# Gated linear attention, pooling mixer, MLP, spatial gating and convolutional feed-forward block

A Trainium2 kernel in raw Bass, and a series of changes to it. Each change is traced through the code, then its result is given.

The sync queue streams weight units of 512 columns into a ring of four slots. ScalarE copies each unit to `whi`, VectorE subtracts to get `wlo`, and PE multiplies with both parts into four PSUM `bank` tensors. In the attention phase two halves of four heads go through eight `LEVELS`: GpSimd writes exponent arguments to `arg`, ScalarE exponentiates them in place, VectorE's `operands` fills `kl` and `qe`, PE's `level` writes scores to `mis`, and VectorE's `keep` moves them to `sc`. The slots of `arg`, `kl`, `qe` and the score banks alternate by level. Counting semaphores such as `h_arg`, `h_exp`, `h_ops`, `h_sc` and `h_evac` order the engines. Later phases add normed results to `x` and load `ws` and `bs` for spatial gating.

## The inputs

The reference program's inputs, by name, type and shape:

~~~text
x: float32 [1, 256, 2048]
w_in: float32 [1, 2048, 5120]
pool_w: float32 [1, 4, 256, 256]
pool_b: float32 [1, 4, 256]
pool_scale: float32 [1, 1024]
lb_logits: float32 [2, 1024]
hgrn_norm_w: float32 [1, 1024]
w_out: float32 [1, 2048, 2048]
norm_mix_pre: float32 [1, 2048]
norm_mix_post: float32 [1, 2048]
norm_mlp_pre: float32 [1, 2048]
norm_mlp_post: float32 [1, 2048]
w_mlp_in: float32 [1, 2048, 8192]
w_mlp_out: float32 [1, 8192, 2048]
c_2: float32 [1, 2048]
ctx_2: float32 [1, 256, 2048]
c_ctx_2: float32 [2048]
ada_w_2: float32 [1, 2048, 12288]
ada_b_2: float32 [1, 12288]
norm_g_2: float32 [1, 2, 2048]
ffn_w_up_2: float32 [1, 2048, 11264]
ffn_conv_w_2: float32 [1, 3, 11264]
ffn_conv_b_2: float32 [1, 11264]
ffn_w_down_2: float32 [1, 5632, 2048]
a_w_in_2: float32 [1, 2048, 8192]
a_g_v_2: float32 [1, 4096]
a_w_s_2: float32 [1, 16, 128, 128]
a_b_s_2: float32 [1, 16, 128]
a_w_out_2: float32 [1, 4096, 2048]
b_w_qkv_2: float32 [0, 2048, 6144]
b_rpb_2: float32 [0, 16, 15, 31]
b_w_out_2: float32 [0, 2048, 2048]
c_w_in_2: float32 [0, 2048, 4096]
c_conv_w_2: float32 [0, 4, 2048]
c_conv_b_2: float32 [0, 2048]
c_w_gate_2: float32 [0, 2, 2, 16, 128, 128]
c_b_gate_2: float32 [0, 2, 2, 16, 128]
c_lam_2: float32 [0, 2, 2048]
c_w_out_2: float32 [0, 2048, 2048]
final_g_2: float32 [2048]
~~~

## The kernel

This version passes the check below. Parts that the changes do not touch are left out, as marked.

~~~python
import concourse.bass as bass
from concourse import mybir
from contextlib import ExitStack, contextmanager
F32 = mybir.dt.float32
F32R = mybir.dt.float32r
I32 = mybir.dt.int32
ACT = mybir.ActivationFunctionType
ALU = mybir.AluOpType
AX = mybir.AxisListType
P = 128
T = 256
D = 2048
KT = D // P
NC = 512
MT = NC // P
UK = 2
UW = UK * NC
RING = 4
GU = KT // UK
EPS = 1e-6
HEADS = 8
HD = 128
POOLT = 8
WINDOWS = (2, 4, 8, 16)
PAD = 16
LEVELS = (128, 64, 32, 16, 8, 4, 2, 1)
FF1 = 8192
FF2T = 5632 // P
AV = 4096
G_IN = 0
G_OUT = 10
G_MLP = 14
G_AV = G_MLP + 32
G_AU = G_AV + 8
G_FF = G_AU + 16
G_FT = G_FF + 24
G_DT = G_FT + 6
DTU = 6
UNITS = GU * G_DT + 4 * DTU
ADA_PER_GROUP = 4
ADA_GROUPS = 48
ADA_PER_VEC = 32
H_A, H_F = 16, 24
class Count:
    def __init__(self, sem):
        self.sem, self.done, self.off = sem, 0, 0
    def value(self):
        return self.off + self.done
    @contextmanager
    def loop(self, i, trips, per):
        off, done = self.off, self.done
        self.off = off + i * per
        yield
        assert self.done - done == per, (self.done - done, per)
        self.off, self.done = off, done + trips * per
def build(nc, xT, wstream, astream, cT, adab, gains, cwp, gvp, bsp, wsT, poolw, poolp, lbl, masks, corr, out):
    ctx = ExitStack()
    with ctx:
        slab = ctx.enter_context(nc.sbuf_tensor("slab", [P, 212800 // 4], F32))
        base = nc.sbuf_base - 212800 if isinstance(nc.sbuf_base, int) else nc.sbuf_base() - 212800
        at = [base]
        def region(size):
            o = at[0]
            at[0] += size
            assert at[0] <= base + 212800, at[0] - base
            return o
        def place(name, offset, shape, dt=F32):
            return nc.alloc_sbuf_tensor_at(name, shape, dt, offset=offset)
        sem = lambda n: ctx.enter_context(nc.semaphore(n))
        KB = 1024
# ... lines 71 to 106 left out
        PW = PAD + T
# ... lines 108 to 115 left out
        NM = 7 * 64 + P
# ... lines 117 to 136 left out
        bank = [ctx.enter_context(nc.psum_tensor(f"bank{i}", [P, NC], F32)) for i in range(4)]
        mis = [ctx.enter_context(nc.psum_tensor(f"mis{i}", [P, NC], F32)) for i in range(4)]
# ... lines 139 to 173 left out
        h_exp = sem("h_exp")
        h_ops = sem("h_ops")
        h_sc = sem("h_sc")
        h_evac = sem("h_evac")
        h_o = sem("h_o")
        h_oc = sem("h_oc")
        p_d = sem("p_d")
        p_mm = sem("p_mm")
        h_gs = sem("h_gs")
        h_og = sem("h_og")
        h_sq = sem("h_sq")
        h_ss = sem("h_ss")
        h_va = sem("h_va")
        h_sd = sem("h_sd")
        silu_e = sem("silu_e")
        lb_s = sem("lb_s")
        cst = sem("cst")
        out_ready = sem("out_ready")
        dve_step = sem("dve_step")
        act_step = sem("act_step")
        ms_ready = sem("ms_ready")
        x_sum = sem("x_sum")
        term_ready = sem("term_ready")
        lg_sum = sem("lg_sum")
        ssv_ready = sem("ssv_ready")
        var_v = sem("var_v")
        sd_v = sem("sd_v")
        def half_level(hf, l):
            return hf * (len(LEVELS) + 1) + l
        def two_before(hf, l):
            if l >= 2:
                return half_level(hf, l - 2)
            return half_level(0, len(LEVELS) - 2 + l) if hf else None
        block = ctx.enter_context(nc.Block())
        def halves(ap, m):
            return ap.rearrange("p (n s m) -> p n s m", s=2, m=m)
        @block.sync
        def _(sp):
            def unit(n, slot):
                if not (isinstance(n, int) and n < RING):
                    sp.wait_ge(lo_ready, n - RING + 1)
                sp.dma_start(raw[:, slot, :], wstream[bass.ds(n, 1), :, :].rearrange("o p w -> p (o w)")
                             ).then_inc(raw_arrived[slot], 16)
            def ada(k, slot, wait=True):
                if wait:
                    sp.wait_ge(ada_used, k - 1)
                sp.dma_start(aring[:, slot, :], astream[bass.ds(k, 1), :, :].rearrange("o p w -> p (o w)")
                             ).then_inc(ada_arrived[slot], 16)
            def group(n, k=None, first=False):
                for i in range(GU):
                    unit(n + i, i % RING)
                    if k is not None and i < ADA_PER_GROUP:
                        ada(k + i, i % 2, wait=not (first and i < 2))
            for i in range(4):
                sp.dma_start(x[:, 4 * i:4 * i + 4, :], xT[:, 4 * i:4 * i + 4, :]).then_inc(x_arrived[i], 16)
            for dst, src in ((gain, gains), (cw, cwp), (gv, gvp), (ab, adab), (cf, cT)):
                sp.dma_start(dst[:], src).then_inc(par_arrived, 16)
            for i in range(RING):
                unit(i, i)
            for dst, src in ((pw, poolw), (pp, poolp), (lb2, lbl), (mk, masks), (cor, corr)):
                sp.dma_start(dst[:], src).then_inc(mix_arrived, 16)
            with sp.Fori(0, G_MLP) as g:
                group(g * GU + RING)
            sp.wait_ge(mix_lo, 8)
            group(G_MLP * GU + RING, 0, first=True)
            with sp.Fori(1, 32) as g:
                group(g * GU + (G_MLP * GU + RING), g * ADA_PER_GROUP)
            sp.wait_ge(x_sum, 16)
            sp.dma_start(ws[:], wsT).then_inc(ws_arrived, 16)
            sp.dma_start(bs[:], bsp.rearrange("(o g) q -> o g q", o=1).to_broadcast([P, 16, P])
                         ).then_inc(ws_arrived, 16)
            with sp.Fori(32, ADA_GROUPS) as g:
                group(g * GU + (G_MLP * GU + RING), g * ADA_PER_GROUP)
            with sp.Fori(G_MLP + ADA_GROUPS, G_DT) as g:
                group(g * GU + RING)
            for n in range(G_DT * GU + RING, UNITS):
                unit(n, n % RING)
            sp.wait_ge(out_ready, 1)
            sp.dma_start(out, acc[:, :, :]).then_inc(out_sent, 16)
            sp.wait_ge(out_sent, 16)
        @block.tensor
        def _(pe):
            def feature_unit(src, kt0, n, slot, first, last, pb, wait=None):
                if wait is not None:
                    pe.wait_ge(*wait)
                pe.wait_ge(lo_ready, n + 1)
                for k in range(UK):
                    for m in range(MT):
# ... lines 262 to 265 left out
                        sp_ = last and k == UK - 1
                        pe.matmul(o, whi[:, slot, c], h, start=st, stop=False, skip_group_check=True)
                        pe.matmul(o, whi[:, slot, c], l, start=False, stop=False, skip_group_check=True)
                        mm = pe.matmul(o, wlo[:, slot, c], h, start=False, stop=sp_, skip_group_check=True)
                mm.then_inc(unit_used, 1)
            def token_unit(kt0, n, slot, first, last, pb, wait=None):
                if wait is not None:
                    pe.wait_ge(*wait)
                pe.wait_ge(lo_ready, n + 1)
                for k in range(UK):
                    c = slice(k * NC, (k + 1) * NC)
                    for b in range(2):
# ... lines 278 to 281 left out
                        pe.matmul(o, l, whi[:, slot, c], start=False, stop=False)
                        mm = pe.matmul(o, h, wlo[:, slot, c], start=False, stop=last and k == UK - 1)
                mm.then_inc(unit_used, 1)
            def group(j, src, pb, n=None, wait=None, token=False, units=GU, s0=0, between=None):
                n = j * GU if n is None else n
                if not (isinstance(j, int) and j < 2):
                    pe.wait_ge(bank_free, j * 2 - 2)
                for u in range(units):
                    w = wait(u) if wait else None
                    if token:
                        token_unit(UK * u, n + u, (s0 + u) % RING, u == 0, u == units - 1, pb, w)
                    else:
                        feature_unit(src, UK * u, n + u, (s0 + u) % RING, u == 0, u == units - 1, pb, w)
                    if between:
                        between(u)
            def stats(s, first=0, last=8):
                for i in range(first, last):
                    pe.wait_ge(sq_ready, 8 * s + i + 1)
                    pe.matmul(mis[2][:, :], inv[:, :], t0[:, i % 2, :], start=i == 0, stop=i == 7
                              ).then_inc(sq_used, 1)
            def stats_between(s, g):
                def between(u):
                    if g and u in (3, 4):
                        stats(s, 2 * g - 5 + u, 2 * g - 4 + u)
                return between
            def ada_reduce(m):
                def between(u):
                    if u == 4:
                        pe.wait_ge(ada_used, m * ADA_PER_VEC + ADA_PER_VEC)
                    if u >= 4:
                        for c in range(4 * (u - 4), 4 * (u - 3)):
                            mm = pe.matmul(mis[3][:, c:c + 1], aacc[:, c * P:(c + 1) * P], one[:, :],
                                           start=True, stop=True)
                    if u == GU - 1:
                        mm.then_inc(ada_sum, 1)
                return between
            def level(hf, l):
                i = l % 2
                b = mis[i]
                pe.wait_ge(h_ops, hf * 8 + l + 1)
                if two_before(hf, l) is not None:
                    pe.wait_ge(h_evac, two_before(hf, l) + 1)
                if LEVELS[l] == 128:
                    for h in range(4):
                        mm = pe.matmul(b[:, h * P:(h + 1) * P], kl[:, i, h * T:h * T + P],
                                       qe[:, i, h * P:(h + 1) * P], start=True, stop=True)
                else:
                    for s in range(8):
                        h, tt = s // 2, s % 2
                        mm = pe.matmul(b[:, s * 64:(s + 1) * 64],
                                       kl[:, i, h * T + tt * P:h * T + (tt + 1) * P],
                                       qe[:, i, s * 64:(s + 1) * 64], start=True, stop=True)
                mm.then_inc(h_sc, 1)
            def diagonal(hf):
                pe.wait_ge(lg_sum, hf + 1)
                if hf:
                    pe.wait_ge(h_evac, half_level(0, len(LEVELS)) + 1)
                for s in range(8):
                    h, tt = s // 2, s % 2
                    mm = pe.matmul(mis[2 + tt][:, h * P:(h + 1) * P], kk[:, h * T + tt * P:h * T + (tt + 1) * P],
                                   qq[:, 4 * hf + h, tt * P:(tt + 1) * P], start=True, stop=True)
                mm.then_inc(h_sc, 1)
            def weigh(hf):
                pe.wait_ge(h_evac, half_level(hf, len(LEVELS)) + 1)
                pe.wait_ge(bank_free, 12)
                if hf == 0:
                    pe.wait_ge(h_evac, half_level(1, len(LEVELS)) + 1)
                for h in range(4):
                    hh = 4 * hf + h
                    b = mis[hh // 2]
                    o = (hh % 2) * T
                    v = [vv[:, c, hh * P:(hh + 1) * P] for c in range(2)]
                    pe.matmul(b[:, o:o + P], v[0], sc[:, hf, 0, h, :], start=True, stop=True)
                    pe.matmul(b[:, o + P:o + T], v[0], sc[:, hf, 2, h, :], start=True, stop=False)
                    mm = pe.matmul(b[:, o + P:o + T], v[1], sc[:, hf, 1, h, :], start=False, stop=True)
                mm.then_inc(h_o, 1)
            def pool():
                pe.wait_ge(p_d, 1)
                pe.wait_ge(h_oc, 2)
                for e in range(POOLT):
                    for k in range(2):
                        mm = pe.matmul(mis[e // 2][:, (e % 2) * T:(e % 2 + 1) * T],
                                       pw[:, 2 * (e // 2) + k, (e % 2) * P:(e % 2 + 1) * P],
                                       uu[:, 2 * (e // 2) + k, PAD:], start=k == 0, stop=k == 1)
                mm.then_inc(p_mm, 1)
            def head_stats(hf):
                pe.wait_ge(h_sq, hf + 1)
                pe.wait_ge(mix_t, 4)
                for i in range(2 * hf, 2 * hf + 2):
                    mm = pe.matmul(mis[i][:, :], inv[:, :], sq8[:, 2 * i:2 * i + 2, :], start=True, stop=True)
                mm.then_inc(h_ss, 1)
            pe.wait_ge(cst, 1)
            stats(0)
# ... lines 375 to 393 left out
                def between(u, g=g):
                    if g == 0 and u == 1:
                        head_stats(1)
                    stats_between(1, g)(u)
# ... lines 398 to 405 left out
                    def between(u, g=g):
                        if g == 3:
                            ada_reduce(q)(u)
                        if last:
                            stats_between(3, g)(u)
# ... lines 411 to 417 left out
            with pe.Fori(0, 3) as p:
                for a in range(2):
                    group(p * 2 + (G_AV + a), xs, 2 * a, wait=xs0(2), token=True)
            for a in range(2):
                group(G_AV + 6 + a, xs, 2 * a, wait=xs0(2), token=True, between=ada_reduce(4) if a else None)
            def spatial(g):
                pe.wait_ge(vs_ready, g + 1)
                pe.wait_ge(hid_lo, g * 2 + (2 + 2 * H_A))
                for t in range(MT):
# ... lines 427 to 430 left out
                    if t % 2:
                        mm.then_inc(mixs_ready, 1)
            pe.wait_ge(ws_arrived, 32)
            for half in range(2):
# ... lines 435 to 459 left out
        def _(act):
            step = Count(act_step)
            def link(ins):
                ins.then_inc(act_step, 1)
                step.done += 1
                act.wait_ge(act_step, step.value())
            def split(n, slot):
                act.wait_ge(raw_arrived[slot], rounds(n, slot))
                if not (isinstance(n, int) and n < RING):
                    act.wait_ge(unit_used, n - RING + 1)
                act.activation(whi[:, slot, :], raw[:, slot, :], ACT.Copy).then_inc(hi_ready, 1)
            def rounds(n, slot):
                return 16 * (n // RING + 1) if isinstance(n, int) else (n - slot) * 4 + 16
# ... lines 473 to 492 left out
            def root(s):
                act.wait_ge(var_ready, s + 1)
                act.activation(ssa[:, :], ssb[:, :], ACT.Sqrt).then_inc(sd_ready, 1)
            def group_squares(s, src, j, g):
                squares(s, src, 2 * g, 2 * g + 2, ready=lambda i: (bank_free, 2 * j + 1 + i % 2))
            def split_xs(z, first=0, last=8):
                for i in range(first, last):
                    act.wait_ge(nt_ready, 8 * z + i + 1)
                    act.activation(xs[:, 2 * i:2 * i + 2, 0:T], t1[:, i % 2, :], ACT.Copy).then_inc(xs_hi, 1)
            def copy_out(dst, j, n, units=GU):
                act.wait_ge(unit_used, n + units)
                for b in range(2):
                    act.activation(dst(b), bank[2 * (j % 2) + b][:, :], ACT.Copy).then_inc(bank_free, 1)
# ... lines 506 to 540 left out
            def gate(j, a, pair, h):
                conv(j, a, pair, 0, h)
                for b in range(2):
                    act.wait_ge(bank_free, j * 2 + (b + 1))
                    act.activation(gt[:, 2 * b:2 * b + 2, :], zt[:, 2 * b:2 * b + 2, :], ACT.Sigmoid
                                   ).then_inc(sg_ready, 1)
            def value(j, a, pair, h, tile):
                conv(j, a, pair, FF2T, h)
                for b in range(2):
                    act.wait_ge(prod_ready, pair * 2 + (b + 1 + 16))
                    act.activation(hs[:, bass.ds(tile + 2 * b, 2), 0:T], t1[:, b, :], ACT.Copy).then_inc(hid_hi, 1)
            def prep(hf):
                act.wait_ge(bank_free, 4 * hf + 4)
                if hf:
                    act.wait_ge(h_ff, 1)
                act.activation(sgf[:, :], fg[:, 4 * hf:4 * hf + 4, :], ACT.Sigmoid).then_inc(h_sg, 1)
                act.wait_ge(h_ff, hf + 1)
                if hf:
                    act.wait_ge(lg_sum, 1)
                act.activation(lgf[:, :], fft[:, :], ACT.Ln).then_inc(h_ln, 1)
            def exps(hf, l):
                i = l
                act.wait_ge(h_arg, hf * 8 + l + 1)
                act.activation(arg[:, i % 2, :, :], arg[:, i % 2, :, :], ACT.Exp).then_inc(h_exp, 1)
            act.wait_ge(cst, 1)
            squares(0, x, ready=lambda i: (x_arrived[i // 2], 16))
            split(0, 0)
            split(1, 1)
            root(0)
            split_xs(0, 0, 1)
            split(2, 2)
            split_xs(0, 1, 2)
            split(3, 3)
            split_xs(0, 2)
            act.wait_ge(par_arrived, 16 * 5)
            act.activation(sc_c[:, :], cf[:, :], ACT.Sigmoid).then_inc(silu_e, 1)
            act.wait_ge(lb_s, 1)
# ... lines 578 to 583 left out
            def gate_heads(hf):
                h4 = slice(4 * hf, 4 * hf + 4)
                act.wait_ge(bank_free, 2 * (8 + hf) + 2)
                act.activation(fg[:, h4, :], fg[:, h4, :], ACT.Sigmoid).then_inc(h_gs, 1)
                act.wait_ge(h_og, hf + 1)
                act.activation(sq8[:, h4, :], oo[:, h4, :], ACT.Square).then_inc(h_sq, 1)
            def root_heads(hf):
                h4 = slice(4 * hf, 4 * hf + 4)
                act.wait_ge(h_va, hf + 1)
                act.activation(sq8[:, h4, :], sq8[:, h4, :], ACT.Sqrt).then_inc(h_sd, 1)
            def mix_half(lo, hi):
                for i in range(lo, hi):
                    act.wait_ge(mix_t, i + 1)
                    src = mixf if i < 4 else oo
                    i4 = i % 4
                    act.activation(hs[:, 2 * i:2 * i + 2, 0:T], src[:, 2 * i4:2 * i4 + 2, :], ACT.Copy
                                   ).then_inc(mix_hi, 1)
            for j in range(G_OUT):
                def after(i, j=j):
                    for hf, j0 in ((0, 2), (1, 4)):
                        l = (j - j0) * 8 + i
                        if l == 0:
                            prep(hf)
                        if 1 <= l <= len(LEVELS):
                            exps(hf, l - 1)
                    if (j, i) == (6, 3):
# ... lines 610 to 633 left out
                def after(i, g=g):
                    if (g, i) == (0, 1):
                        root_heads(1)
                    if (g, i) == (0, 2):
                        mix_half(6, 8)
                def evac(j=G_OUT + g, g=g):
                    copy_out(lambda b: acc[:, 4 * g + 2 * b:4 * g + 2 * b + 2, :], j, j * GU)
                    group_squares(1, acc, j, g)
# ... lines 642 to 662 left out
            root(3)
            squares(4, x, ready=lambda i: (x_sum, i + 9))
            root(4)
            split_xs(2)
# ... lines 667 to 673 left out
            for half in range(2):
# ... lines 675 to 679 left out
                if half:
                    for g in range(4):
                        j = G_AU + 12 + g
                        body(j * GU, lambda: group_squares(5, x, j, g))
                else:
                    with act.Fori(0, 2) as p:
                        for a in range(2):
# ... lines 687 to 689 left out
            with act.Fori(0, 2) as c:
                with act.Fori(0, 4) as p:
                    j = c * 12 + p * 2 + G_FF
                    pair = c * 4 + p
                    body(j * GU, lambda: gate(j, 0, pair, pair + H_F), late=True)
                    body((j + 1) * GU, lambda: value(j + 1, 1, pair, pair + H_F, p * 4), late=True)
                with act.Fori(0, 2) as p:
                    for a in range(2):
                        body((c * 12 + p * 2 + (G_FF + 8 + a)) * GU, lambda: None)
            with act.Fori(0, 3) as p:
                j = p * 2 + G_FT
                body(j * GU, lambda: gate(j, 0, p + 8, p + (H_F + 8)), late=True)
                body((j + 1) * GU, lambda: value(j + 1, 1, p + 8, p + (H_F + 8), p * 4), late=True)
            for g in range(4):
                body(G_DT * GU + g * DTU, lambda: group_squares(6, x, G_DT + g, g), units=DTU, s0=2 * (g % 2))
            root(6)
        @block.gpsimd
        def _(pool):
            def args(hf, l):
                i, m = l, LEVELS[l]
                n = 4 * T // (2 * m)
                if hf * 8 + l >= 2:
                    pool.wait_ge(h_ops, hf * 8 + l - 1)
                v = halves(bb[:, :], m)
                end = v[:, :, 0, m - 1:m].to_broadcast([P, n, m])
                o = arg[:, i % 2, :, :].rearrange("p s (n m) -> p s n m", m=m)
                pool.tensor_tensor(o[:, 0], end, v[:, :, 0, :], ALU.subtract)
                if m == 128:
                    pool.tensor_copy(o[:, 1], v[:, :, 1, :]).then_inc(h_arg, 1)
                else:
                    pool.tensor_tensor(o[:, 1], v[:, :, 1, :], end, ALU.subtract).then_inc(h_arg, 1)
            for hf in range(2):
                pool.wait_ge(lg_sum, hf + 1)
                for l in range(len(LEVELS)):
                    args(hf, l)
        @block.vector
        def _(dve):
            step = Count(dve_step)
            adas = Count(ada_used)
            def link(ins):
                ins.then_inc(dve_step, 1)
                step.done += 1
                dve.wait_ge(dve_step, step.value())
            def split(n, slot):
                dve.wait_ge(hi_ready, n + 1)
                dve.tensor_tensor(wlo[:, slot, :], raw[:, slot, :], whi[:, slot, :].bitcast(F32), ALU.subtract
                                  ).then_inc(lo_ready, 1)
            def ada(k, slot, kt, half):
                dve.wait_ge(ada_arrived[slot], (k - slot) * 8 + 16)
                a = aacc[:, half * UW:(half + 1) * UW]
                dve.wait_ge(ada_used, k)
                dve.scalar_tensor_tensor(out=a, in0=aring[:, slot, :], scalar=sc_c[:, bass.ds(kt, 1)], in1=a,
                                         op0=ALU.mult, op1=ALU.add).then_inc(ada_used, 1)
            def body(n, evac, units=GU, s0=0, after=None, k=None, kt=None, pre=None, late=False):
                if pre:
                    pre()
                for i in range(units):
                    if i == units - 1 and not late:
                        evac()
                    if isinstance(n, int) and n + RING + i >= UNITS:
                        continue
                    split(n + RING + i, (s0 + i) % RING)
                    if k is not None and i < ADA_PER_GROUP:
                        ada(k + i, i % 2, kt + i // 2, i % 2)
                    if after:
# ... lines 755 to 757 left out
            def ada_take(m):
                dve.wait_ge(ada_sum, m + 1)
                dve.tensor_tensor(mod[:, bass.ds(m, 1), :], mis[3][:, 0:KT], ab[:, bass.ds(m, 1), :], ALU.add)
                link(dve.memset(aacc[:, :], 0.0))
            def mean(s):
                dve.wait_ge(sq_used, 8 * s + 8)
                link(dve.tensor_copy(ssa[:, :], mis[2][:, 0:T]))
                dve.scalar_tensor_tensor(out=ssb[:, :], in0=mis[2][:, T:2 * T], scalar=EPS, in1=ssa[:, :],
                                         op0=ALU.add, op1=ALU.add).then_inc(var_ready, 1)
            def invert(s):
                dve.wait_ge(sd_ready, s + 1)
                link(dve.reciprocal(rstd[:, :], ssa[:, :]))
            def root(s):
                mean(s)
                invert(s)
            def normed_into_x(v, g):
                for i in range(9):
                    if i < 8:
                        for t in range(2 * i, 2 * i + 2):
                            ins = dve.scalar_tensor_tensor(out=acc[:, t, :], in0=acc[:, t, :],
                                                           scalar=gain[:, g, t:t + 1], in1=rstd[:, :],
                                                           op0=ALU.mult, op1=ALU.mult)
                        ins.then_inc(term_ready, 1)
                    if i >= 1:
                        c = slice(2 * i - 2, 2 * i)
                        dve.wait_ge(term_ready, 8 * v + i)
                        dve.tensor_tensor(x[:, c, :], x[:, c, :], acc[:, c, :], ALU.add).then_inc(x_sum, 1)
            def make_xs(z, gn, shift=None, meanwhile=None):
                def normed(i):
                    if i >= 2:
                        dve.wait_ge(xs_lo, 8 * z + i - 1)
                    for m in range(2):
                        ins = dve.scalar_tensor_tensor(out=t1[:, i % 2, m * T:(m + 1) * T], in0=x[:, 2 * i + m, :],
                                                       scalar=gn[:, 2 * i + m:2 * i + m + 1], in1=rstd[:, :],
                                                       op0=ALU.mult, op1=ALU.mult)
                    if shift is not None:
                        link(ins)
                        for m in range(2):
                            tt = t1[:, i % 2, m * T:(m + 1) * T]
                            ins = dve.tensor_scalar(tt, tt, shift[:, 2 * i + m:2 * i + m + 1], None, ALU.add)
                    ins.then_inc(nt_ready, 1)
                normed(0)
                for i in range(8):
                    if i < 7:
                        normed(i + 1)
                    dve.wait_ge(xs_hi, 8 * z + i + 1)
                    dve.tensor_tensor(xs[:, 2 * i:2 * i + 2, T:2 * T], t1[:, i % 2, :].rearrange("p (a t) -> p a t", a=2),
                                      xs[:, 2 * i:2 * i + 2, 0:T].bitcast(F32), ALU.subtract).then_inc(xs_lo, 1)
                    if meanwhile:
                        meanwhile(i)
            def hidden_lo(h, tile, b):
                dve.wait_ge(hid_hi, h * 2 + (b + 1))
                dve.tensor_tensor(hs[:, bass.ds(tile + 2 * b, 2), T:2 * T], t1[:, b, :].rearrange("p (a t) -> p a t", a=2),
                                  hs[:, bass.ds(tile + 2 * b, 2), 0:T].bitcast(F32), ALU.subtract).then_inc(hid_lo, 1)
            def add_up(j, a, tile):
                dve.wait_ge(unit_used, j * GU + GU)
                for b in range(2):
                    o = acc[:, bass.ds(tile + 2 * b, 2), :]
                    dve.tensor_tensor(o, bank[2 * a + b][:, :].rearrange("p (a t) -> p a t", a=2), o, ALU.add
                                      ).then_inc(bank_free, 1)
# ... lines 818 to 826 left out
            def scaled_v(g):
                for b in range(2):
                    ins = dve.tensor_scalar(vs[:, b, :], vtok[:, b, bass.ds(g * NC, NC)], rv[:, b:b + 1], None, ALU.mult)
                ins.then_inc(vs_ready, 1)
# ... lines 831 to 844 left out
            def conv(j, a, pair, off):
                for b in range(2):
                    dve.wait_ge(zt_ready, pair * 4 + (b + 1 + (2 if off else 0)))
                    for tap in (0, 2):
                        for m in range(2):
                            tile = pair * 4 + (off + 2 * b + m)
                            o = zt[:, 2 * b + m, 1:T] if tap == 0 else zt[:, 2 * b + m, 0:T - 1]
                            s = m * T + (0 if tap == 0 else 1)
                            ins = dve.scalar_tensor_tensor(out=o, in0=bank[2 * a + b][:, s:s + T - 1],
                                                           scalar=cw[:, bass.ds(tile, 1), tap], in1=o,
# ... lines 855 to 872 left out
            def prep(hf):
                dve.wait_ge(h_sg, hf + 1)
                if hf:
                    dve.wait_ge(h_arg, len(LEVELS))
                    dve.wait_ge(h_sc, len(LEVELS) + 1)
                link(dve.tensor_scalar(kk[:, :], sgf[:, :], -1.0, 1.0, ALU.mult, ALU.add))
                for h in range(4):
                    hh, c = 4 * hf + h, slice(h * T, (h + 1) * T)
                    ins = dve.tensor_scalar(fft[:, c], sgf[:, c], oml[:, hh:hh + 1], lbt[:, hh:hh + 1], ALU.mult, ALU.add)
                ins.then_inc(h_ff, 1)
                for h in range(4):
                    hh, c = 4 * hf + h, slice(h * T, (h + 1) * T)
                    ins = dve.tensor_scalar(kk[:, c], kk[:, c], oml[:, hh:hh + 1], None, ALU.mult)
                link(ins)
                dve.wait_ge(h_ln, hf + 1)
                for s in range(8):
                    c = slice(s * P, (s + 1) * P)
                    ins = dve.tensor_tensor_scan(bb[:, c], ones128, lgf[:, c], 0.0, ALU.mult, ALU.add)
                ins.then_inc(lg_sum, 1)
            def operands(hf, l):
                i, m = l, LEVELS[l]
                dve.wait_ge(h_exp, hf * 8 + l + 1)
                if two_before(hf, l) is not None:
                    dve.wait_ge(h_sc, two_before(hf, l) + 1)
                e = arg[:, i % 2, :, :].rearrange("p s (n m) -> p s n m", m=m)
                dve.tensor_tensor(halves(kl[:, i % 2, :], m)[:, :, 0, :], halves(kk[:, :], m)[:, :, 0, :], e[:, 0], ALU.mult)
                qh = qq[:, 4 * hf:4 * hf + 4, :].rearrange("p h t -> p (h t)")
                dve.tensor_tensor(qe[:, i % 2, :].rearrange("p (n m) -> p n m", m=m), halves(qh, m)[:, :, 1, :], e[:, 1],
                                  ALU.mult).then_inc(h_ops, 1)
            def keep(hf, l):
                i = half_level(hf, l)
                dve.wait_ge(h_sc, i + 1)
                if l >= 2:
                    dve.wait_ge(h_evac, i)
                if l == len(LEVELS):
                    for tt in range(2):
                        ins = dve.copy_predicated(sc[:, hf, tt, :, :],
                                                  mk[:, NM - P:].rearrange("p (o t) -> p o t", o=1).to_broadcast([P, 4, P]),
                                                  mis[2 + tt][:, :].rearrange("p (h t) -> p h t", h=4))
                    ins.then_inc(h_evac, 1)
                    return
                m, b = LEVELS[l], mis[l % 2]
                if m == 128:
                    dve.tensor_copy(sc[:, hf, 2, :, :], b[:, :].rearrange("p (h t) -> p h t", h=4)).then_inc(h_evac, 1)
                    return
                mask = mk[:, (l - 1) * 64:l * 64].rearrange("p (n m) -> p n m", m=m)
                n = 64 // m
                for tt in range(2):
                    for h in range(4):
                        o = halves(sc[:, hf, tt, h, :], m)[:, :, 1, :]
                        d = b[:, (2 * h + tt) * 64:(2 * h + tt + 1) * 64].rearrange("p (n m) -> p n m", m=m)
                        ins = dve.copy_predicated(o, mask, d)
                ins.then_inc(h_evac, 1)
            def pooled():
                dve.wait_ge(bank_free, 16)
                link(dve.tensor_tensor(sa[:, :, 1:], uu[:, :, 1:], uu[:, :, :PW - 1], ALU.add))
                link(dve.tensor_tensor(sb_[:, 2:, 3:], sa[:, 2:, 3:], sa[:, 2:, 1:PW - 2], ALU.add))
# ... lines 930 to 942 left out
            def mix_lower(i):
                src = mixf if i < 4 else oo
                i4 = i % 4
                dve.wait_ge(mix_hi, i + 1)
                dve.tensor_tensor(hs[:, 2 * i:2 * i + 2, T:2 * T], src[:, 2 * i4:2 * i4 + 2, :],
                                  hs[:, 2 * i:2 * i + 2, 0:T].bitcast(F32), ALU.subtract).then_inc(mix_lo, 1)
            def pool_out():
                dve.wait_ge(p_mm, 1)
                for e in range(POOLT):
                    ins = dve.tensor_scalar(mixf[:, e, :], mis[e // 2][:, (e % 2) * T:(e % 2 + 1) * T], pp[:, 0, e:e + 1],
                                            pp[:, 1, e:e + 1], ALU.add, ALU.mult)
                    if e % 2:
                        ins.then_inc(mix_t, 1)
            def gate_heads(hf):
                h4 = slice(4 * hf, 4 * hf + 4)
                dve.wait_ge(h_gs, hf + 1)
                dve.wait_ge(h_oc, 2)
                dve.tensor_tensor(oo[:, h4, :], oo[:, h4, :], fg[:, h4, :], ALU.mult).then_inc(h_og, 1)
            def norm_heads(hf):
                dve.wait_ge(h_ss, hf + 1)
                for i in range(2 * hf, 2 * hf + 2):
                    ins = dve.tensor_scalar(sq8[:, 2 * i:2 * i + 2, :], mis[i][:, :].rearrange("p (a t) -> p a t", a=2),
                                            float(D // HD), EPS, ALU.mult, ALU.add)
                ins.then_inc(h_va, 1)
# ... lines 967 to 975 left out
            dve.memset(t1[:, :, :], 0.0).then_inc(hid_lo, 2)
            dve.memset(kl[:, :, :], 0.0)
            ones128_t = place("ones128_t", o_hs + 31 * KB, [P, P])
            ones128 = ones128_t[:, :]
# ... lines 980 to 987 left out
            invert(0)
            make_xs(0, gain[:, 0, :], meanwhile=lambda i: split(2 + i, 2 + i) if i < 2 else None)
            dve.wait_ge(mix_arrived, 16 * 5)
            link(dve.tensor_tensor(lbm[:, :], lb2[:, 0, :], lb2[:, 1, :], ALU.max))
            link(dve.tensor_tensor(lb2[:, 0, :], lb2[:, 0, :], lbm[:, :], ALU.subtract))
            dve.tensor_tensor(lb2[:, 1, :], lb2[:, 1, :], lbm[:, :], ALU.subtract).then_inc(lb_s, 1)
            dve.wait_ge(silu_e, 1)
            link(dve.tensor_tensor(sc_c[:, :], sc_c[:, :], cf[:, :], ALU.mult))
            dve.wait_ge(lb_s, 2)
            link(dve.tensor_tensor(lbm[:, :], lb2[:, 0, :], lb2[:, 1, :], ALU.add))
            link(dve.reciprocal(lbm[:, :], lbm[:, :]))
            link(dve.tensor_tensor(lbt[:, :], lb2[:, 0, :], lbm[:, :], ALU.mult))
            link(dve.tensor_scalar(oml[:, :], lbt[:, :], -1.0, 1.0, ALU.mult, ALU.add))
            for j in range(G_OUT):
                def after(i, j=j):
                    for hf, j0 in ((0, 2), (1, 4)):
                        l = (j - j0) * 8 + i
                        if l == 0:
                            prep(hf)
                        if 1 <= l <= len(LEVELS):
                            operands(hf, l - 1)
                        if 3 <= l <= len(LEVELS) + 3:
                            keep(hf, l - 3)
                    if (j, i) == (6, 0):
                        dve.wait_ge(h_sc, 18)
                        dve.memset(uu[:, :, 0:PAD], 0.0)
                        link(dve.memset(sa[:, :, 0:PAD], 0.0))
                        dve.memset(sb_[:, :, 0:PAD], 0.0).then_inc(ms_ready, 1)
                    if (j, i) == (8, 0):
                        pooled()
                    if (j, i) == (8, 6):
                        pool_out()
                        for k in range(4):
                            mix_lower(k)
                    if (j, i) == (9, 0):
                        gate_heads(0)
                    if (j, i) == (9, 2):
                        norm_heads(0)
                    if (j, i) == (9, 4):
                        mix_lower(4)
                        mix_lower(5)
                body(j * GU, lambda: gate_heads(1) if j == G_OUT - 1 else None, after=after)
            for g in range(4):
                def after(i, g=g):
# ... lines 1032 to 1047 left out
                        g = q * 8 + p * 2 + a
                        h = q * 4 + p * 2 + a
                        body(j * GU, lambda: [hidden_lo(h, p * 8 + 4 * a, b) for b in range(2)],
                             k=g * ADA_PER_GROUP, kt=p * 4 + 2 * a)
                with dve.Fori(0, 2) as p:
                    for a in range(2):
                        j = q * 8 + p * 2 + (G_MLP + 4 + a)
                        g = q * 8 + p * 2 + (4 + a)
                        body(j * GU, lambda: add_up(j, a, p * 8 + 4 * a), k=g * ADA_PER_GROUP, kt=p * 4 + (8 + 2 * a))
                ada_take(q)
            with dve.Fori(0, 4) as q, step.loop(q, 4, 1):
                mlp_quarter(q)
            root(3)
            normed_into_x(1, 3)
            root(4)
            link(dve.scalar_tensor_tensor(out=geff[:, :], in0=mod[:, 1, :], scalar=1.0, in1=gain[:, 4, :],
                                          op0=ALU.add, op1=ALU.mult))
            make_xs(2, geff[:, :], shift=mod[:, 0, :])
            with dve.Fori(0, 4) as p:
                for a in range(2):
                    j = p * 2 + (G_AV + a)
                    body(j * GU, lambda: None, k=(p * 2 + (32 + a)) * ADA_PER_GROUP, kt=p * 4 + 2 * a)
            ada_take(4)
            dve.wait_ge(ssv_ready, 1)
            for b in range(2):
                ins = dve.tensor_reduce(rv[:, b:b + 1], ssv[:, b, :], AX.X, ALU.add)
            link(ins)
            dve.tensor_scalar(rv[:, :], rv[:, :], 1.0 / AV, EPS, ALU.mult, ALU.add).then_inc(var_v, 1)
            dve.wait_ge(sd_v, 1)
            link(dve.reciprocal(rv[:, :], rv[:, :]))
            dve.wait_ge(ws_arrived, 32)
            for half in range(2):
                with dve.Fori(0, 2) as p, step.loop(p, 2, 4):
                    for a in range(2):
                        j = p * 2 + (G_AU + 8 * half + a)
                        g = p * 2 + (4 * half + a)
                        kw = dict(k=(p * 2 + (40 + a)) * ADA_PER_GROUP, kt=p * 4 + 2 * a) if half == 0 else {}
                        body(j * GU, lambda: spatial_gate(j, g, g + H_A, p * 8 + 4 * a), pre=lambda: scaled_v(g), **kw)
                with dve.Fori(0, 2) as p:
                    for a in range(2):
                        j = p * 2 + (G_AU + 8 * half + 4 + a)
                        kw = dict(k=(p * 2 + (44 + a)) * ADA_PER_GROUP, kt=p * 4 + (8 + 2 * a)) if half == 0 else {}
                        body(j * GU, lambda: gated_into_x(j * GU + GU, a, p * 8 + 4 * a, 2), **kw)
                if half == 0:
# ... lines 1092 to 1096 left out
            with dve.Fori(0, 2) as c, step.loop(c, 2, 16):
                with dve.Fori(0, 4) as p, step.loop(p, 4, 4):
                    j = c * 12 + p * 2 + G_FF
                    pair = c * 4 + p
                    body(j * GU, lambda: gate(j, 0, pair), late=True)
                    body((j + 1) * GU, lambda: value(j + 1, 1, pair, pair + H_F, p * 4), late=True)
                with dve.Fori(0, 2) as p:
                    for a in range(2):
                        j = c * 12 + p * 2 + (G_FF + 8 + a)
                        body(j * GU, lambda: gated_into_x(j * GU + GU, a, p * 8 + 4 * a, 5))
            with dve.Fori(0, 3) as p, step.loop(p, 3, 4):
                j = p * 2 + G_FT
                body(j * GU, lambda: gate(j, 0, p + 8), late=True)
                body((j + 1) * GU, lambda: value(j + 1, 1, p + 8, p + (H_F + 8), p * 4), late=True)
            for g in range(4):
# ... lines 1112 to 1118 left out
def kernel(**inputs):
# ... lines 1120 to 1122 left out
    def get(name):
        return np.asarray(inputs[name])
    def units(w, cols, rows=None):
        w = w if rows is None else w[rows[0]:rows[1]]
        k = w.shape[0] // (UK * P)
        return [w[:, c:c + NC].reshape(k, UK, P, NC).transpose(0, 2, 1, 3).reshape(k, P, UW) for c in cols]
# ... lines 1129 to 1149 left out
    def cols(v):
        return v.reshape(-1, P).T
# ... lines 1152 to 1184 left out
    for name, a in arrays.items():
        a = arrays[name] = np.ascontiguousarray(a)
        args.append(nc.dram_tensor(name, a.shape, mybir.dt.from_np(a.dtype), kind="ExternalInput").ap())
    args.append(nc.dram_tensor("outT", (P, KT, T), F32, kind="ExternalOutput").ap())
# ... lines 1189 to 1192 left out
~~~

## The check

Each version is built for the chip and then run in the instruction-level simulator with its race detector on. The run must end, and the outputs must be finite and agree with the reference within bounds. A version can fail by a data race (a PSUM bank conflict among them), a semaphore race, a deadlock, NaN or inf, wrong values, a read of memory that it has not written, or a refusal by the build. The simulator fills memory that was never written with NaN and refuses most reads of bytes that still belong to an earlier tile.

## Change 1, to the kernel above

~~~diff
--- before.py
+++ after.py
@@ -188,6 +188,7 @@
         silu_e = sem("silu_e")
         lb_s = sem("lb_s")
         cst = sem("cst")
+        acc_copied = sem("acc_copied")
         out_ready = sem("out_ready")
         dve_step = sem("dve_step")
         act_step = sem("act_step")
@@ -200,10 +201,6 @@
         sd_v = sem("sd_v")
         def half_level(hf, l):
             return hf * (len(LEVELS) + 1) + l
-        def two_before(hf, l):
-            if l >= 2:
-                return half_level(hf, l - 2)
-            return half_level(0, len(LEVELS) - 2 + l) if hf else None
         block = ctx.enter_context(nc.Block())
         def halves(ap, m):
             return ap.rearrange("p (n s m) -> p n s m", s=2, m=m)
@@ -238,7 +235,7 @@
             group(G_MLP * GU + RING, 0, first=True)
             with sp.Fori(1, 32) as g:
                 group(g * GU + (G_MLP * GU + RING), g * ADA_PER_GROUP)
-            sp.wait_ge(x_sum, 16)
+            sp.wait_ge(acc_copied, 1)
             sp.dma_start(ws[:], wsT).then_inc(ws_arrived, 16)
             sp.dma_start(bs[:], bsp.rearrange("(o g) q -> o g q", o=1).to_broadcast([P, 16, P])
                          ).then_inc(ws_arrived, 16)
@@ -316,24 +313,25 @@
                         mm.then_inc(ada_sum, 1)
                 return between
             def level(hf, l):
-                i = l % 2
-                b = mis[i]
-                pe.wait_ge(h_ops, hf * 8 + l + 1)
-                if two_before(hf, l) is not None:
-                    pe.wait_ge(h_evac, two_before(hf, l) + 1)
+                i = half_level(hf, l)
+                b = mis[i % 2]
+                pe.wait_ge(h_ops, i + 1)
+                if i >= 2:
+                    pe.wait_ge(h_evac, i - 1)
                 if LEVELS[l] == 128:
                     for h in range(4):
-                        mm = pe.matmul(b[:, h * P:(h + 1) * P], kl[:, i, h * T:h * T + P],
-                                       qe[:, i, h * P:(h + 1) * P], start=True, stop=True)
+                        mm = pe.matmul(b[:, h * P:(h + 1) * P], kl[:, i % 2, h * T:h * T + P],
+                                       qe[:, i % 2, h * P:(h + 1) * P], start=True, stop=True)
                 else:
                     for s in range(8):
                         h, tt = s // 2, s % 2
                         mm = pe.matmul(b[:, s * 64:(s + 1) * 64],
-                                       kl[:, i, h * T + tt * P:h * T + (tt + 1) * P],
-                                       qe[:, i, s * 64:(s + 1) * 64], start=True, stop=True)
+                                       kl[:, i % 2, h * T + tt * P:h * T + (tt + 1) * P],
+                                       qe[:, i % 2, s * 64:(s + 1) * 64], start=True, stop=True)
                 mm.then_inc(h_sc, 1)
             def diagonal(hf):
-                pe.wait_ge(lg_sum, hf + 1)
+                i = half_level(hf, len(LEVELS))
+                pe.wait_ge(h_ops, i + 1)
                 if hf:
                     pe.wait_ge(h_evac, half_level(0, len(LEVELS)) + 1)
                 for s in range(8):
@@ -559,7 +557,7 @@
                     act.wait_ge(lg_sum, 1)
                 act.activation(lgf[:, :], fft[:, :], ACT.Ln).then_inc(h_ln, 1)
             def exps(hf, l):
-                i = l
+                i = half_level(hf, l)
                 act.wait_ge(h_arg, hf * 8 + l + 1)
                 act.activation(arg[:, i % 2, :, :], arg[:, i % 2, :, :], ACT.Exp).then_inc(h_exp, 1)
             act.wait_ge(cst, 1)
@@ -706,10 +704,10 @@
         @block.gpsimd
         def _(pool):
             def args(hf, l):
-                i, m = l, LEVELS[l]
+                i, m = half_level(hf, l), LEVELS[l]
                 n = 4 * T // (2 * m)
-                if hf * 8 + l >= 2:
-                    pool.wait_ge(h_ops, hf * 8 + l - 1)
+                if i >= 2:
+                    pool.wait_ge(h_ops, i - 1)
                 v = halves(bb[:, :], m)
                 end = v[:, :, 0, m - 1:m].to_broadcast([P, n, m])
                 o = arg[:, i % 2, :, :].rearrange("p s (n m) -> p s n m", m=m)
@@ -890,10 +888,14 @@
                     ins = dve.tensor_tensor_scan(bb[:, c], ones128, lgf[:, c], 0.0, ALU.mult, ALU.add)
                 ins.then_inc(lg_sum, 1)
             def operands(hf, l):
-                i, m = l, LEVELS[l]
+                i = half_level(hf, l)
+                if l == len(LEVELS):
+                    dve.nop().then_inc(h_ops, 1)
+                    return
+                m = LEVELS[l]
                 dve.wait_ge(h_exp, hf * 8 + l + 1)
-                if two_before(hf, l) is not None:
-                    dve.wait_ge(h_sc, two_before(hf, l) + 1)
+                if i >= 2:
+                    dve.wait_ge(h_sc, i - 1)
                 e = arg[:, i % 2, :, :].rearrange("p s (n m) -> p s n m", m=m)
                 dve.tensor_tensor(halves(kl[:, i % 2, :], m)[:, :, 0, :], halves(kk[:, :], m)[:, :, 0, :], e[:, 0], ALU.mult)
                 qh = qq[:, 4 * hf:4 * hf + 4, :].rearrange("p h t -> p (h t)")
@@ -911,7 +913,7 @@
                                                   mis[2 + tt][:, :].rearrange("p (h t) -> p h t", h=4))
                     ins.then_inc(h_evac, 1)
                     return
-                m, b = LEVELS[l], mis[l % 2]
+                m, b = LEVELS[l], mis[i % 2]
                 if m == 128:
                     dve.tensor_copy(sc[:, hf, 2, :, :], b[:, :].rearrange("p (h t) -> p h t", h=4)).then_inc(h_evac, 1)
                     return
@@ -1006,6 +1008,8 @@
                             prep(hf)
                         if 1 <= l <= len(LEVELS):
                             operands(hf, l - 1)
+                        if l == len(LEVELS) + 1:
+                            operands(hf, l - 1)
                         if 3 <= l <= len(LEVELS) + 3:
                             keep(hf, l - 3)
                     if (j, i) == (6, 0):
@@ -1060,6 +1064,7 @@
             root(3)
             normed_into_x(1, 3)
             root(4)
+            dve.nop().then_inc(acc_copied, 1)
             link(dve.scalar_tensor_tensor(out=geff[:, :], in0=mod[:, 1, :], scalar=1.0, in1=gain[:, 4, :],
                                           op0=ALU.add, op1=ALU.mult))
             make_xs(2, geff[:, :], shift=mod[:, 0, :])
~~~

The change indexes `level`, `exps`, `args`, `operands` and `keep` by `half_level`, counts the diagonal step in `h_ops` through a `dve.nop()`, and gates the `ws` load on a new `acc_copied`. Two things are to be checked: whether each `h_ops` value, nop increment included, implies that the operands its waiter needs are complete, and whether `arg`, `kl`, `qe` and `mis` slots agree across engines in both halves.

At step `l == len(LEVELS)` the vector engine runs `operands(0, 7)`, whose last `tensor_tensor` carries the eighth `h_ops` increment. One step later `operands(0, 8)` issues `dve.nop().then_inc(h_ops, 1)`. Between them stand `keep(0, 5)`, waiting for `h_sc` 6 and `h_evac` 5, and a `split`, waiting for `hi_ready`. None of these waits needs `operands(0, 7)` to be complete. The Trainium skill's page on PSUM states that a nop belongs to the sequencer, which waits only for earlier instructions to be dispatched, so its increment can fire while they are in flight.

`level(0, 7)` has `i` equal to 7 and runs `pe.wait_ge(h_ops, i + 1)`, a threshold of 8. Seven finished operand steps plus the nop also make 8. Two unordered increments can therefore meet that wait, and PE may read slot 1 of `kl` and `qe` while they are being written.

The slots agree: all five functions use `half_level(hf, l)` modulo 2, so level 0 of half 1 is slot 1 everywhere. The fault is the race on `h_ops`.

Verdict: it fails with a semaphore race.

Result: the version failed with a semaphore race.

~~~text
SemaphoreRace: PE (I-1396) waits for semaphore $143 h_ops >= 8, which can be met by DVE (I-15027) (incremented it to 8) and also by DVE (I-15040) (incremented it to 9): on hardware the wait may pass after either.
~~~

## Change 2, to the kernel above

~~~diff
--- before.py
+++ after.py
@@ -188,6 +188,7 @@
         silu_e = sem("silu_e")
         lb_s = sem("lb_s")
         cst = sem("cst")
+        acc_copied = sem("acc_copied")
         out_ready = sem("out_ready")
         dve_step = sem("dve_step")
         act_step = sem("act_step")
@@ -238,7 +239,7 @@
             group(G_MLP * GU + RING, 0, first=True)
             with sp.Fori(1, 32) as g:
                 group(g * GU + (G_MLP * GU + RING), g * ADA_PER_GROUP)
-            sp.wait_ge(x_sum, 16)
+            sp.wait_ge(acc_copied, 1)
             sp.dma_start(ws[:], wsT).then_inc(ws_arrived, 16)
             sp.dma_start(bs[:], bsp.rearrange("(o g) q -> o g q", o=1).to_broadcast([P, 16, P])
                          ).then_inc(ws_arrived, 16)
@@ -1060,6 +1061,7 @@
             root(3)
             normed_into_x(1, 3)
             root(4)
+            dve.nop().then_inc(acc_copied, 1)
             link(dve.scalar_tensor_tensor(out=geff[:, :], in0=mod[:, 1, :], scalar=1.0, in1=gain[:, 4, :],
                                           op0=ALU.add, op1=ALU.mult))
             make_xs(2, geff[:, :], shift=mod[:, 0, :])
~~~

The change adds a semaphore `acc_copied`, raised by a `dve.nop()` after `root(4)`, and makes the sync queue wait for it instead of `x_sum` before loading `ws` and `bs`. Two things are to be checked: whether every read of `acc` in `normed_into_x(1, 3)` has completed when that nop increments `acc_copied`, and whether `root(4)` can finish without any transfer queued behind the new wait.

`squares(4, x, ready=lambda i: (x_sum, i + 9))` names `x_sum` 16 for its last step, and that count is carried by the add in `normed_into_x(1, 3)` that reads the last two tiles of `acc`. PE's `stats` for s = 4 turns those squares into `sq_used` 40, for which `mean(4)` waits. `invert(4)` then ends in `link(dve.reciprocal(rstd[:, :], ssa[:, :]))`, which holds the queue until that reciprocal is complete. The nop is issued past both waits, so every read of `acc` in that function has completed when `acc_copied` rises.

Ahead of the new wait the sync queue issues groups up to g = 31: its last unit is 248 + 116 + 7 = 371 and its last `ada` is 127. The last MLP `body` before `root(4)` has j = 45 and splits units up to 360 + 4 + 7 = 371. Unit 372 is first split after `make_xs(2, geff[:, :], shift=mod[:, 0, :])`, past the nop. `ws_arrived` is awaited only after the `G_AV` groups. `root(4)` needs no transfer behind the wait, so the wait ends.

Verdict: it passes the check.

Result: the version passed the check.

## Change 3, on top of change 2

~~~diff
--- before.py
+++ after.py
@@ -239,7 +239,7 @@
             group(G_MLP * GU + RING, 0, first=True)
             with sp.Fori(1, 32) as g:
                 group(g * GU + (G_MLP * GU + RING), g * ADA_PER_GROUP)
-            sp.wait_ge(acc_copied, 1)
+            sp.wait_ge(x_sum, 16)
             sp.dma_start(ws[:], wsT).then_inc(ws_arrived, 16)
             sp.dma_start(bs[:], bsp.rearrange("(o g) q -> o g q", o=1).to_broadcast([P, 16, P])
                          ).then_inc(ws_arrived, 16)
~~~

The change makes the sync queue wait for `x_sum` to reach 16 again before loading `ws` and `bs`, while the vector engine's `dve.nop()` still raises `acc_copied`. Two things are to be checked: whether `x_sum` at 16 implies that the last access to `acc` in `normed_into_x(1, 3)` is complete, and whether `acc_copied` can be raised with no waiter without affecting any other ordering.

`normed_into_x` attaches one `x_sum` increment to each of its eight adds into `x`. With v = 1 it waits for `term_ready` 9 to 16, and ScalarE's `squares(4, x, ready=lambda i: (x_sum, i + 9))` names the matching `x_sum` counts 9 to 16. The increments sit on the adds themselves, and the Trainium skill's page on PSUM states that such updates fire on completion. A value of 16 needs all eight adds of this call, including the one that reads `acc` tiles 14 and 15. Each add waited for the `term_ready` raised by the second of the two multiplies that wrote its tiles, so the writes to `acc` are complete as well.

`dve.nop().then_inc(acc_copied, 1)` stays between `root(4)` and the `geff` step. No `wait_ge` names `acc_copied` now. The nop reads and writes no buffer, and it touches neither `dve_step` nor `step.done`. `root(4)` ends in its own `link`, and the `geff` step is wrapped in another, so their counts are unchanged.

The sync wait is met by work that needs units only up to 371, all requested before it.

Verdict: it passes the check.

Result: the version passed the check.

## Change 4, to the kernel above

~~~diff
--- before.py
+++ after.py
@@ -911,7 +911,7 @@
                                                   mis[2 + tt][:, :].rearrange("p (h t) -> p h t", h=4))
                     ins.then_inc(h_evac, 1)
                     return
-                m, b = LEVELS[l], mis[l % 2]
+                m, b = LEVELS[l], mis[i % 2]
                 if m == 128:
                     dve.tensor_copy(sc[:, hf, 2, :, :], b[:, :].rearrange("p (h t) -> p h t", h=4)).then_inc(h_evac, 1)
                     return
~~~

The change makes `keep` choose its score bank as `mis[i % 2]`, with `i` from `half_level(hf, l)`, instead of `mis[l % 2]`. Two things are to be checked: whether `keep` reads the same `mis` bank that `level` wrote for that level in both halves, and whether the `h_sc` and `h_evac` waits order each read of that bank against the matmuls that fill it.

`level` sets `i = l % 2` and writes `mis[i]`. In `keep`, `i` is `half_level(hf, l)`, which is `l` in half 0 and 9 + `l` in half 1. Half 0 keeps matching parities. In half 1 they are opposite: `level(1, 0)` writes `mis[0]`, while `keep(1, 0)` copies from `mis[1]`.

`keep(1, 0)` waits for `h_sc` 10, which is nine counts of half 0 plus `level(1, 0)`. In half 1 the bank `mis[1]` is first filled by `level(1, 1)`, whose count is 11. That step waits for `h_ops` 10 and, since `two_before(1, 1)` is 7, for `h_evac` 8. `after` runs `operands(1, 1)` one step before `keep(1, 0)`, and `keep(1, 0)` itself raises `h_evac` to 10, so nothing holds the matmuls back for the copy.

PE therefore writes `mis[1]` while the `tensor_copy` for m = 128 reads it, unordered. The Trainium skill's page on PSUM says the hardware does not arbitrate such a pair and the read can return wrong data. The copy would also bring another level's scores into `sc`, but the bank conflict is met at the read itself.

Verdict: it fails with a data race.

Result: the version failed with a data race.

~~~text
PsumBankConflict: PSUM bank conflict (core 0): DVE READ(mis1) and the earlier PE WRITE(mis1) both use PSUM bank 5, partitions 0-31, and nothing orders them: the earlier instruction is PE instruction #925 and engine DVE is only synchronized with PE instructions through #908. Two engines may not access one 2048-byte PSUM bank within the same 32-partition quadrant at the same time, reads included and whether or not their bytes overlap (here partitions 0-127 on PE and 0-127 on DVE): the bank is one single-ported RAM per partition and the hardware does not arbitrate. On trn2 the NEFF runs to completion and NRT reports TRAINIUM_NC_ERROR_TYPE_PSUM_COLLISION (NRT_EXEC_COMPLETED_WITH_ERR, code 1004), a colliding read can return corrupted data and a colliding Activation or DVE write is mostly dropped; measured for every pairing of a PE write, an Activation read or write and a DVE read or write in one block, clean across quadrants and across banks. Order the two with a semaphore wait, or put them on different banks. (neuron-cc's scheduler fences such pairs, in a pass concourse does not run; Tile serializes the accesses to each PSUM bank.)
[cut]
~~~

## Change 5, on top of change 2

~~~diff
--- before.py
+++ after.py
@@ -707,10 +707,10 @@
         @block.gpsimd
         def _(pool):
             def args(hf, l):
-                i, m = l, LEVELS[l]
+                i, m = half_level(hf, l), LEVELS[l]
                 n = 4 * T // (2 * m)
-                if hf * 8 + l >= 2:
-                    pool.wait_ge(h_ops, hf * 8 + l - 1)
+                if i >= 2:
+                    pool.wait_ge(h_ops, i - 1)
                 v = halves(bb[:, :], m)
                 end = v[:, :, 0, m - 1:m].to_broadcast([P, n, m])
                 o = arg[:, i % 2, :, :].rearrange("p s (n m) -> p s n m", m=m)
~~~

The change makes `args` take its `arg` slot and its `h_ops` wait from `half_level(hf, l)` instead of from `l` and `hf * 8 + l`. Two things are to be checked: whether `args` writes the `arg` slot that `exps` and `operands` use for the same level in both halves, and whether `h_ops` at `i - 1` implies that the slot's previous contents have been read.

In half 1 `args` has `i` = 9 + `l`, while `exps` has `i = l` and `operands` has `i, m = l, LEVELS[l]`. `args(1, 0)` writes `arg` slot 1 and raises `h_arg` to 9. `exps(1, 0)` waits for exactly that 9 and then exponentiates slot 0. Slot 0 still holds the exponentials of level 6 of half 0, so they are exponentiated a second time and `operands(1, 0)` multiplies `kk` and `qq` by them. `args(1, 1)` then fills slot 0, while `exps(1, 1)` takes slot 1, which holds the arguments for m = 128, and uses them for m = 64. Each later level of half 1 uses the arguments of the level before it.

`operands` raises `h_ops` once per level, eight per half. In half 1 the threshold `i - 1` is 8 + `l`, reached when the preceding `operands` step is complete. That step read the very slot that `args(1, l)` overwrites, so the write follows every read and no race arises. Each wait is also reachable, since that preceding `operands` step needs no `args` later than its own level's.

The run ends with wrong decay factors for heads 4 to 7, and the output values are wrong.

Verdict: it gives wrong values.

Result: the version gave wrong values.

~~~text
output 0 (1, 256, 2048): relative error 4.818e-01 (under 2e-2 is asked for); farthest at (0, 199, 632): 2.721806526184082 for -3.7840118408203125
~~~

## Change 6, to the kernel above

~~~diff
--- before.py
+++ after.py
@@ -706,10 +706,10 @@
         @block.gpsimd
         def _(pool):
             def args(hf, l):
-                i, m = l, LEVELS[l]
+                i, m = half_level(hf, l), LEVELS[l]
                 n = 4 * T // (2 * m)
-                if hf * 8 + l >= 2:
-                    pool.wait_ge(h_ops, hf * 8 + l - 1)
+                if i >= 2:
+                    pool.wait_ge(h_ops, i - 1)
                 v = halves(bb[:, :], m)
                 end = v[:, :, 0, m - 1:m].to_broadcast([P, n, m])
                 o = arg[:, i % 2, :, :].rearrange("p s (n m) -> p s n m", m=m)
~~~

The change computes the index `i` in `args` with `half_level(hf, l)` and uses it for both the `arg` slot parity and the `h_ops` threshold. Two things are to be checked: whether the threshold `i - 1` matches how `operands` counts `h_ops` across the two halves, and whether the `arg` slot filled by `args` is the one `exps` and `operands` access for that level.

`operands` increments `h_ops` once per level and has no step for the diagonal, so half 0 contributes 8 and `operands(1, l)` brings the count to 9 + `l`. In half 1 `half_level` gives `args` the index 9 + `l`, so the threshold `i - 1` is 8 + `l`, which is the completion of the preceding level's `operands`. For `l` = 0 that is `operands(0, 7)`. The threshold is reachable, because that `operands` needs no `args` later than its own level's, and it stops `args` from overwriting a slot still being read.

`arg[:, i % 2, :, :]` in `args` now has, in half 1, the parity of 9 + `l`, while `exps` and `operands` index by `l`. For `l` = 0 `args` fills slot 1, yet `exps(1, 0)`, released by `h_arg` 9, works on slot 0, which holds finished exponentials from level 6 of half 0. For `l` = 1 `exps` takes slot 1, holding the arguments of m = 128, and `operands` reads them in the m = 64 layout.

Every level of half 1 therefore multiplies `kk` and `qq` by another level's factors. The accesses are ordered and finite, so the outcome is wrong values.

Verdict: it gives wrong values.

Result: the version gave wrong values.

~~~text
output 0 (1, 256, 2048): relative error 4.818e-01 (under 2e-2 is asked for); farthest at (0, 199, 632): 2.721806526184082 for -3.784005641937256
~~~

## Change 7, on top of change 2

~~~diff
--- before.py
+++ after.py
@@ -891,10 +891,14 @@
                     ins = dve.tensor_tensor_scan(bb[:, c], ones128, lgf[:, c], 0.0, ALU.mult, ALU.add)
                 ins.then_inc(lg_sum, 1)
             def operands(hf, l):
-                i, m = l, LEVELS[l]
+                i = half_level(hf, l)
+                if l == len(LEVELS):
+                    dve.nop().then_inc(h_ops, 1)
+                    return
+                m = LEVELS[l]
                 dve.wait_ge(h_exp, hf * 8 + l + 1)
-                if two_before(hf, l) is not None:
-                    dve.wait_ge(h_sc, two_before(hf, l) + 1)
+                if i >= 2:
+                    dve.wait_ge(h_sc, i - 1)
                 e = arg[:, i % 2, :, :].rearrange("p s (n m) -> p s n m", m=m)
                 dve.tensor_tensor(halves(kl[:, i % 2, :], m)[:, :, 0, :], halves(kk[:, :], m)[:, :, 0, :], e[:, 0], ALU.mult)
                 qh = qq[:, 4 * hf:4 * hf + 4, :].rearrange("p h t -> p (h t)")
~~~

The change indexes `operands` by `half_level(hf, l)` for its slots and its `h_sc` wait, and adds a branch that raises `h_ops` through a `dve.nop()` when `l == len(LEVELS)`. Two things are to be checked: whether the `arg`, `kl` and `qe` slots in `operands` match those of `exps` and `level` in both halves, and whether `h_ops` reaches exactly the counts that `level` and `args` expect.

In half 1 `operands` takes `i` = 9 + `l`, while `exps` has `i = l`, `args` has `i, m = l, LEVELS[l]` and `level` has `i = l % 2`. `operands(1, 0)` therefore reads `arg` slot 1, although `args(1, 0)` and `exps(1, 0)` prepared slot 0. It waits for `h_exp` 9, which covers GpSimd only through `args(1, 0)`, and for `h_sc` 8, raised by `level(0, 7)`. `args(1, 1)` writes slot 1 and waits only for `h_ops` 8, raised by `operands(0, 7)`. `operands(1, 0)` raises 9, so GpSimd does not wait for it, and it does not wait for `h_arg` 10. The first multiply reads slot 1 while GpSimd may be writing it: a data race on `arg`.

`after` calls `operands(hf, l - 1)` only for arguments 0 to 7, so the nop branch never runs. `h_ops` rises by eight per half, as `level` and `args` expect.

A second fault is that `kl` and `qe` land in slot 1 while `level(1, 0)` reads slot 0. `level(1, 0)` needs `h_ops` 9, raised only after that multiply, so the race on `arg` is met first.

Verdict: it fails with a data race.

Result: the version failed with a data race.

~~~text
RaceCondition: Single-core race (core 0)
READ(arg_77) without proper synchronization with prior op WRITE(arg_77) which is Pool instruction #24, but this READ is only synchronized with Pool instructions through #23.
Prior Instruction I-14780 :  PL TensorTensor wait:S[h_ops]>=8 out=[dt.float32@arg_77_set+1024:[[2048, 128], [1, 512]]] in=[dt.float32@bb_75_set+63:[[1024, 128], [128, 8], [0, 64]], dt.float32@bb_75_set:[[1024, 128], [128, 8], [1, 64]]] op=AluOpType.subtract 
Current Instruction I-15105 : DVE TensorTensor wait:S[h_sc]>=8 out=[dt.float32@kl_76_set+1024:[[2048, 128], [256, 4], [1, 128]]] in=[dt.float32@kk_74_set:[[1024, 128], [256, 4], [1, 128]], dt.float32@arg_77_set+1024:[[2048, 128], [1, 512]]] op=AluOpType.mult 
~~~
